# A change to a kernel

A Trainium2 kernel in raw Bass. Each change is traced through the code before it is run; then its result is given, and at the end why.

## The inputs

From the reference program:

~~~python
D_MODEL = 1024
BATCH = 1
SEQ = 256
DEPTH = 2
BRANCH_WIDTH = D_MODEL // 2
N_BRANCH = 3
POOL_WINDOWS = (2, 4, 8, 16)
POOL_GROUPS = len(POOL_WINDOWS)
POOL_WIDTH = BRANCH_WIDTH
POOL_GROUP_DIM = POOL_WIDTH // POOL_GROUPS
DA_HEAD_DIM = 64
DA_WIDTH = BRANCH_WIDTH
DA_HEADS = DA_WIDTH // (2 * DA_HEAD_DIM)
Q_BLOCK = 128
REL_BUCKETS = 32
REL_MAX_DIST = 128
RW_WIDTH = BRANCH_WIDTH
RW_HEAD_DIM = 64
RW_HEADS = RW_WIDTH // RW_HEAD_DIM
DECAY_RANK = 64
ICLR_RANK = 64
GATE_RANK = 128
RW_LOW = 2 * DECAY_RANK + 2 * ICLR_RANK + GATE_RANK
RW_SHIFT_WIDTH = 3 * RW_WIDTH + RW_LOW
RW_SPLITS = [RW_WIDTH, 2 * RW_WIDTH, 3 * RW_WIDTH,
             3 * RW_WIDTH + 2 * DECAY_RANK, 3 * RW_WIDTH + 2 * DECAY_RANK + 2 * ICLR_RANK]
GN_EPS = 64e-5
IN_SPLITS = [POOL_WIDTH, POOL_WIDTH + DA_WIDTH, POOL_WIDTH + 2 * DA_WIDTH,
             POOL_WIDTH + 3 * DA_WIDTH, POOL_WIDTH + 3 * DA_WIDTH + RW_SHIFT_WIDTH]
D_FF = 4 * D_MODEL
LN_EPS = 1e-5
GRID_W = 64
def setup_inputs(seed=0):
    out = dict(first_inputs(seed))
    for name, value in second_inputs(seed + 1).items():
        if name != "x":
            out[name + "_2"] = value
    return out
def setup_inputs(seed=0):
    import zlib
    import numpy as np
    out = dict(_drawn_inputs(seed))
    spreads = {}
    factors = {'ln0_b': 3.689,
     'pool_scale': 8.0,
     'da_lambda': 3.172,
     'da_subln_g': 8.0,
     'rw_w2': 8.0,
     'rw_a0': 8.0,
     'rw_k_k': 8.0,
     'rw_k_a': 8.0,
     'rw_r_k': 2.945,
     'rw_gn_g': 8.0,
     'rw_gn_b': 27.86,
     'b_gate': 8.0,
     'ln1_b': 3.308,
     'ln2_b': 3.36,
     'ada_b_2': 3.361,
     'norm_mix_g_2': 2.691,
     'attn_sinks_2': 64.0,
     'ssm_conv_b_2': 24.165,
     'ssm_D_2': 129.488,
     'ssm_norm_g_2': 3.747,
     'norm_ffn_g_2': 2.74}
    for name, (base, spread) in spreads.items():
        noise = np.random.default_rng([zlib.crc32(name.encode()), seed]).standard_normal(out[name].shape)
        drawn = base * np.exp(spread * noise) if base else spread * noise
        out[name] = __import__('jax').numpy.asarray(drawn.astype(out[name].dtype))
    for name, factor in factors.items():
        out[name] = (out[name] * factor).astype(out[name].dtype)
    return out
~~~

## The kernel

This version passes the check below. Parts that the changes do not touch are left out, as marked.

~~~python
from contextlib import ExitStack
import math
import numpy as np
import concourse.bass as bass
import concourse.mybir as mybir
F32 = mybir.dt.float32
ALU = mybir.AluOpType
ACT = mybir.ActivationFunctionType
AX = mybir.AxisListType
P = 128
T = 256
NT = T // P
# ... lines 13 to 26 left out
LEVELS = 6
NSLOT = 4
SLAB = 2048
NBANK = 8
HB = 64
C_ID, C_ONE, C_BON, C_MSK, C_LVL, C_SCN, C_POOL, C_IDC, C_SEL = 0, 128, 256, 384, 896, 1664, 2176, 4224, 4288
# ... lines 33 to 40 stand in the diff
POOL_WINDOWS = (2, 4, 8, 16)
EPS2 = 1e-6
NHQ, NKV = 16, 4
QD = NHQ * 64
FF2 = 2816
NF2 = FF2 // P
# ... lines 47 to 58 left out
def build(nc, io):
    with ExitStack() as ctx:
        MEM = ctx.enter_context(nc.sbuf_tensor("MEM", [P, 53200], F32))
        PS = ctx.enter_context(nc.psum_tensor("PS", [P, NBANK, 512], F32))
        sems = {}
        def S(name):
            if name not in sems:
                sems[name] = ctx.enter_context(nc.semaphore(name))
            return sems[name]
        cursor = [0]
        def mem(*shape, at=None):
            n = int(np.prod(shape))
            if at is None:
                at = cursor[0]
                cursor[0] += n
            assert at + n <= 53200, (at, n)
            ap = MEM[:, at:at + n]
            if len(shape) == 2:
                ap = ap.rearrange("p (a b) -> p a b", b=shape[1])
            elif len(shape) == 3:
                ap = ap.rearrange("p (a b c) -> p a b c", b=shape[1], c=shape[2])
            elif len(shape) == 4:
                ap = ap.rearrange("p (a b c d) -> p a b c d", b=shape[1], c=shape[2], d=shape[3])
            elif len(shape) == 5:
                ap = ap.rearrange("p (a b c d e) -> p a b c d e", b=shape[1], c=shape[2], d=shape[3], e=shape[4])
            return ap
        RING = mem(NSLOT, SLAB)
        CST = mem(5248)
        XTOK = mem(NT, D)
        XT = mem(KT, T)
# ... lines 89 to 94 stand in the diff
        GTE = mem(KT, T, at=cursor[0] - 2 * D)
        MRG = mem(KT, T)
        YA = mem(4, T)
        YB = mem(4, T)
        keep = cursor[0]
# ... lines 100 to 105 left out
        part = cursor[0]
# ... lines 107 to 117 left out
        ZT = mem(NZ, T + 2, at=part)
        SIG = mem(2, 4, T, at=part)
        CS = mem(2, 4, T, at=part + 2048)
        ZS = mem(NZ, T, at=part + 4096)
        KKT = mem(4, T, at=part + 7936)
# ... lines 123 to 129 stand in the diff
        UC = [mem(4, HB, at=part + GRP * i + 2560) for i in range(2)]
        UT = [mem(4, HB, at=part + GRP * i + 2816) for i in range(2)]
        UM = [mem(2, 4, HB, at=part + GRP * i + 3072) for i in range(2)]
        BKT = [mem(4, P, at=part + GRP * i + 4096) for i in range(2)]
        RH = [mem(4, 64, at=part + GRP * i + 4608) for i in range(2)]
        SA = [mem(4, 64, at=part + GRP * i + 4864) for i in range(2)]
        ST = mem(2, 4, 64, at=part + 2 * GRP)
        OH = mem(512, at=part)
        BV = mem(1024, at=part + 1024)
        FLIP = mem(P, at=part + 512)
        RB = mem(4, at=part + 700)
        BRAW = mem(NH1, NT, T, at=part + 2048)
# ... lines 142 to 220 left out
        ident = CST[:, C_ID:C_ID + P]
        bones = CST[:, C_BON:C_BON + P]
        MSK = CST[:, C_MSK:C_MSK + 512].rearrange("p (d n) -> p d n", d=2)
        LVL = CST[:, C_LVL:C_LVL + 2 * LEVELS * HB].rearrange("p (d m n) -> p d m n", d=2, m=LEVELS)
# ... lines 225 to 243 left out
        ACC = mem(9, 2, 512, at=part)
        AROW = mem(256, at=part + 9216)
        assert part + 12032 <= 53200
        LAMT = SM[:, 144:160]
        DLP = mem(DEPTH, 4, 64, at=part + 4096 + 2048)
        DLT = mem(DEPTH, 2, 64, at=part + 4096 + 2048 + 512)
# ... lines 250 to 252 left out
        tiles_in = {}
        n_read = {"act": 0, "dve": 0}
        eaten = {"act": 0, "dve": 0}
        def filled(eng, by, key):
            n, who, rv, bank = prods[key]
            assert who == by, key
            eaten[by] += 1
            assert eaten[by] == rv, ("consumed out of order", key, eaten[by], rv)
            eng.wait_ge(S("bank_filled"), n + 1)
            return PS[:, bank, :]
        def peek(eng, key):
            n, who, rv, bank = prods[key]
            eng.wait_ge(S("bank_filled"), n + 1)
            return PS[:, bank, :]
        def bank_of(key):
            return PS[:, prods[key][3], :]
        def emptied(eng, key):
            n, who, rv, bank = prods[key]
            eng.wait_ge(S("bank_read_by_" + who), rv)
# ... lines 272 to 293 left out
        def _(pe):
# ... lines 295 to 417 left out
            def ada_turned(n):
# ... lines 419 to 422 left out
                for j in range(2):
                    ins = pe.transpose(bank[:, j * P:(j + 1) * P], AROW[:, j * P:(j + 1) * P], ident)
# ... lines 425 to 427 left out
            def turn_normed_tile(n, t, banks):
                pe.wait_ge(S("rms_normed"), normed_before[3] + t + 1)
                for half, bank in enumerate(banks):
                    for k in range(4):
                        kk = 4 * half + k
                        ins = pe.transpose(bank[:, k * P:(k + 1) * P], XN[:, t, kk * P:(kk + 1) * P], ident)
# ... lines 434 to 436 left out
            def turn_tile(n, t, banks):
                pe.wait_ge(S("ln_tile_done"), NT * n + t + 1)
                for half, bank in enumerate(banks):
                    for k in range(4):
                        kk = 4 * half + k
                        ins = pe.transpose(bank[:, k * P:(k + 1) * P], XTOK[:, t, kk * P:(kk + 1) * P], ident)
# ... lines 443 to 456 left out
            for l in range(DEPTH):
# ... lines 458 to 508 left out
                def turn_p(h):
                    pe.wait_ge(S("attn_weights"), NT * (NH1 * l + h + 1))
                    bank = take(("pT", l, h), "act")
                    for k in range(NT):
                        for q in range(NT):
                            ins = pe.transpose(bank[:, k * T + q * P:k * T + (q + 1) * P], AT[:, (NT * h + q) % 4, k * P:(k + 1) * P], ident)
# ... lines 515 to 524 left out
                def turn_o(h):
                    pe.wait_ge(S("attn_normed"), NH1 * l + h + 1)
                    bank = take(("yb", l, h), "dve")
                    for q in range(NT):
                        ins = pe.transpose(bank[:, q * P:(q + 1) * P], OT[:, h % 2, q, :], ident)
# ... lines 530 to 597 left out
                def fill(tiles):
                    while tiles:
                        tiles -= next(gate_run)
                def slot(pair, name):
                    tiles_in[l, pair, name] = sum(next(gate_run) for _ in range(FILL_SLOT[name][pair]))
# ... lines 603 to 620 left out
                fill(FILL_LORA)
                pe.wait_ge(S("z_shifted"), NZ * (l + 1))
                for t in range(NT):
                    bank = take(("vtk", l, t), "act")
                    for c in range(4):
                        ins = pe.transpose(bank[:, c * P:(c + 1) * P], ZS[:, 8 + c, t * P:(t + 1) * P], ident)
# ... lines 627 to 631 left out
                fill(FILL_DECAY)
# ... lines 633 to 636 left out
                def scores(g, part):
                    d, c, wave, inst = instances(g)
                    pe.wait_ge(S("rwkv_scaled"), 2 * l + 2)
                    banks = [take((("sl", "sk")[part], l, g, half), "dve") for half in range(2)]
                    for j in range(2):
                        for half in range(2):
                            i, ct, pb, h = inst[2 * j + half]
                            rhs = KR[pb:pb + 64, d, ct, c, :, :].rearrange("p a b -> p (a b)")
                            ins = pe.matmul(banks[half][:, 256 * j:256 * j + 256], BK[pb:pb + 64, d, ct, c, part, :], rhs, start=True, stop=True)
                            if j == 1:
                                done(ins)
                def keys_turned(g):
                    d, c, wave, inst = instances(g)
                    bank = take(("bkt", l, g), "act")
                    for j in range(2):
                        for b in range(2):
                            ins = pe.transpose(bank[:, (2 * j + b) * P:(2 * j + b + 1) * P], BK[:, d, inst[2 * j][1], c, b, :], ident)
                    done(ins)
                def keys_flipped(g):
                    i2 = g % 2
                    emptied(pe, ("sl", l, g, 1))
# ... lines 658 to 664 stand in the diff
                    banks = [take(key, by) for key in keys]
                    for i in range(4):
                        for g, bank in zip(gs, banks):
                            for o in halves:
                                to = HB - o if g % 2 else o
                                ins = pe.matmul(bank[to:to + HB, i * HB:(i + 1) * HB], left(g)[o:o + HB, i, :], right(g)[o:o + HB, i, :], start=True, stop=True)
                            if i == 3:
                                done(ins)
                def level_z(gs, m):
                    for g in gs:
                        pe.wait_ge(S("level_masked"), 2 * (LEVELS - 1) * (4 * l + g // 2) + 2 * (m - 1) + g % 2 + 1)
                        if m == 1:
                            pe.wait_ge(S("inverse_begun"), 8 * l + g + 1)
                        else:
                            emptied(pe, ("dx", l, g, m - 1))
                    four_blocks(gs, [("Z", l, g, m) for g in gs], "act", lambda g: UM[g % 2][:, m % 2, :, :], lambda g: UC[g % 2])
                def level_x(gs, m):
                    for g in gs:
                        emptied(pe, ("Z", l, g, m))
                        if m > 1:
# ... lines 685 to 690 stand in the diff
                        emptied(pe, ("dxt", l, g, LEVELS - 1))
                    banks = [take(("W", l, g), "act") for g in gs]
# ... lines 693 to 699 stand in the diff
                def cross_right(gs):
                    for g in gs:
                        emptied(pe, ("W", l, g))
                    banks = [take(("XO", l, g), "act") for g in gs]
                    for i in range(4):
# ... lines 705 to 711 stand in the diff
                def right_side(g):
                    i2 = g % 2
                    d, c, wave, inst = instances(g)
                    emptied(pe, ("sk", l, g, 1))
                    if wave == 1:
                        emptied(pe, ("st", l, g - 4))
                    banks = [take(("rh", l, g, half), "act") for half in range(2)]
                    o = [banks[i % 2][:, (i // 2) * 64:(i // 2 + 1) * 64] for i in range(4)]
                    for half in range(2):
                        for i, ct, pb, h in inst[half::2]:
                            ins = pe.matmul(o[i], AK[i2][:, i, 0:P], VTK[:, c, 64 * h:64 * h + 64], start=i < 2, stop=wave == 0 and i >= 2)
                        if wave == 0:
                            done(ins)
                    if wave == 1:
                        for i, ct, pb, h in inst:
                            ins = pe.matmul(o[i], KR[pb:pb + 64, d, ct, c, 0, :], ST[pb:pb + 64, d, ct, :], start=False, stop=i >= 2)
                            if i >= 2:
                                done(ins)
                def solve(g):
                    i2 = g % 2
                    emptied(pe, ("XO", l, g))
# ... lines 733 to 739 stand in the diff
                    d, c, wave, inst = instances(g)
                    emptied(pe, ("sa", l, g))
                    if wave == 0:
                        bank = take(("st", l, g), "dve")
                        for i, ct, pb, h in inst:
                            o = bank[pb:pb + 64, (i // 2) * 64:(i // 2) * 64 + 64]
                            pe.matmul(o, BKT[i2][:, 2 * (i // 2), pb:pb + 64], SA[i2][:, i, :], start=True, stop=False)
                            ins = pe.matmul(o, BKT[i2][:, 2 * (i // 2) + 1, pb:pb + 64], VTK[:, c, 64 * h:64 * h + 64], start=False, stop=True)
                        done(ins)
# ... lines 749 to 782 stand in the diff
                    cross_right(gs)
                    slot(pair, "XO")
                    for g in gs:
                        solve(g)
                    slot(pair, "sa")
                    for g in gs:
                        outputs(g)
                fill(FILL_IN_PAIRS - sum(v for (ll, _, _), v in tiles_in.items() if ll == l))
# ... lines 791 to 795 left out
                fill(FILL_MEAN)
# ... lines 797 to 800 left out
                fill(FILL_VAR)
# ... lines 802 to 838 left out
            def gate_rows(n, l, which, streams):
                pe.wait_ge(S("mods_ready" if l else "gains_ready"), 1)
                for t in range(streams):
                    for half in range(2):
                        bank = take(("gr", n, t, half), "act")
                        for k in range(4):
                            g = MODF[:, l, t, which, 4 * half + k:4 * half + k + 1].to_broadcast([P, P])
                            ins = pe.matmul(bank[:, k * P:(k + 1) * P], g, ident, start=True, stop=True)
# ... lines 847 to 856 left out
            def seven_products(w, c0, l, kind, s):
# ... lines 858 to 876 left out
                def x_summed(step):
                    if n in firsts:
                        pe.wait_ge(S("x_summed"), 3 * firsts.index(n) + step)
# ... lines 880 to 892 left out
            def down_sevens(w):
                x, y = slice(0, T), slice(T, 2 * T)
                for half in range(2):
                    mine = [i for i in range(len(DOWN7)) if DOWN7[i][0] == half]
                    for group in [[i] for i in mine[:-2]] + [mine[-2:]]:
# ... lines 898 to 906 left out
                        for name in DOWN_BANKS:
# ... lines 908 to 926 left out
                            elif name == "p4":
# ... lines 928 to 935 left out
            def down_narrow(w):
# ... lines 937 to 939 left out
                for half in range(2):
                    mine = [i for i in range(len(NARROW)) if NARROW[i][0] == half]
                    for group in [[i] for i in mine[:-2]] + [mine[-2:]]:
# ... lines 943 to 951 left out
                        for name in ("p1", "p6", "p7", "p5", "p4", "p2", "p3") if last else ("p1", "p2", "p3", "p6", "p7", "p5", "p4"):
# ... lines 953 to 972 left out
                            elif name == "p4":
# ... lines 974 to 979 left out
            def gate_by_tile(l):
# ... lines 981 to 984 left out
                def part(c, t):
# ... lines 986 to 990 left out
                part(0, 0)
                part(1, 0)
                turn_normed_tile(3, 1, later)
                for half, bank in enumerate(rows):
                    for k in range(4):
                        g = MODF[:, l, 0, 5, 4 * half + k:4 * half + k + 1].to_broadcast([P, P])
                        ins = pe.matmul(bank[:, k * P:(k + 1) * P], g, ident, start=True, stop=True)
# ... lines 998 to 1000 left out
                for c in range(2):
                    done(part(c, 1))
# ... lines 1003 to 1155 left out
            for i in range(16, 24, 2):
# ... lines 1157 to 1159 left out
                if i == 20:
                    pe.wait_ge(S("dt_ready"), 1)
                    bank = take(("tk",), "act")
                    for n, (src, lo) in enumerate(((CUM, 0), (DT, 0), (WS, 0))):
                        for t in range(NT):
                            ins = pe.transpose(bank[:, (2 * n + t) * 64:(2 * n + t + 1) * 64], src[0:64, lo + t * P:lo + (t + 1) * P], ident[0:64, 0:64])
# ... lines 1166 to 1233 left out
        def _(act):
# ... lines 1235 to 1242 left out
            def copy(key, out, view=lambda b: b, func=ACT.Copy, **kw):
                b = filled(act, "act", key)
                act.activation(out, view(b), func, **kw).then_inc(S("bank_read_by_act"), 1)
# ... lines 1246 to 1256 left out
            def squares2(n, tiles=None):
                for t in tiles or RMS_TILES[n]:
                    if n:
                        act.wait_ge(S("x_tiled"), tiled_at[n, t])
                    elif t < NT:
# ... lines 1262 to 1265 left out
            def gate_rows(n, streams):
                for t in range(streams):
                    for half in range(2):
                        copy(("gr", n, t, half), GR[:, t, 512 * half:512 * half + 512])
# ... lines 1270 to 1287 left out
            for l in range(DEPTH):
                act.wait_ge(S("const_loaded"), 32)
                for t in range(NT):
                    turned(2 * l, t)
                    if t:
                        copy(("u", l, 1, 0), UTK[:, 0, 256:512], lambda b: b[:, 0:256])
                    if l == 0 and t == 0:
                        copy("bvec", BV[0:NH1, 0:512], lambda b: b[0:NH1, 0:512])
# ... lines 1296 to 1300 left out
                    if l and t == 0:
                        emptied(act, ("mod", 24 * (l - 1)))
                        copy(("modrow", 24 * (l - 1) + 18), AROW, lambda b: b[:, 0:256])
                    for s in range(1 + t):
                        copy(("u", l, s, t), UTK[:, t, 256 * s:256 * s + 256], lambda b: b[:, 0:256])
# ... lines 1306 to 1310 left out
                for h in range(NH1):
                    copy(("q", l, h), QT[:, h, :], lambda b: b[:, 0:T], scale=0.125)
                for h in (1, 3):
                    copy(("k", l, h), KTT[:, h, :], lambda b: b[:, 0:T])
                for s in range(2):
                    for t in range(NT):
                        copy(("v", l, s, t), VA[:, t, 256 * s:256 * s + 256], lambda b: b[:, 0:256])
# ... lines 1318 to 1333 left out
                def p_turned(h):
                    copy(("pT", l, h), PT[:, h % 2, :, :].rearrange("p a b -> p (a b)"))
# ... lines 1336 to 1369 left out
                for d in range(2):
                    for c in range(4):
                        copy(("dec", l, d, c), SIG[:, d, c, :], lambda b: b[:, 0:T], ACT.Sigmoid, bias=PV[:, l, V_W0 + 4 * d + c:V_W0 + 4 * d + c + 1])
                for d in range(2):
                    for c in range(4):
                        copy(("icl", l, d, c), IC[:, d, c, :], lambda b: b[:, 0:T], ACT.Sigmoid, bias=PV[:, l, V_A0 + 4 * d + c:V_A0 + 4 * d + c + 1])
                emptied(act, ("yb", l, NH1 - 1))
                for c in range(4):
                    copy(("gat", l, c), GT[:, c, :], lambda b: b[:, 0:T])
                root(2 * l + 1)
                def gate_work():
                    for n in range(3):
                        for c in range(8):
                            if n:
                                act.wait_ge(S("gated"), 24 * l + 8 * (n - 1) + c + 1)
                            elif c == 0:
                                act.wait_ge(S("x_gained"), NT * (2 * l + 1))
                            copy(("gl", l, n, c), GTE[:, c, :], lambda b: b[:, 0:T], ACT.Sigmoid, bias=PV[:, l, V_BG + 8 * n + c:V_BG + 8 * n + c + 1])
# ... lines 1388 to 1392 left out
                def fill(tiles):
                    for _ in range(tiles):
                        next(gate_run)
# ... lines 1396 to 1399 left out
                    act.activation(KR[:, d, :, :, 1, :], lay(CS[:, d, :, :]), ACT.Exp, scale=-KAPPA).then_inc(S("decay_exp"), 1)
                    act.activation(BK[:, d, :, :, 0, :], lay(CS[:, d, :, :]), ACT.Exp, scale=KAPPA).then_inc(S("decay_exp"), 1)
                    act.activation(BK[:, d, :, :, 1, :], lay(CS[:, d, :, :]), ACT.Exp, scale=KAPPA).then_inc(S("decay_exp"), 1)
                fill(FILL_LORA)
                for t in range(NT):
# ... lines 1405 to 1427 stand in the diff
                        q = HB - HB * (g % 2)
                        copy(("W", l, g), flat(ZI[g % 2][q:q + HB, :, :]), lambda b: b[q:q + HB, 0:256])
# ... lines 1430 to 1436 stand in the diff
                        copy(("sa", l, g), flat(SA[g % 2][:, :, :]), lambda b: b[:, 0:256])
                    slot("sa")
                fill(FILL_IN_PAIRS - sum(v for (ll, _, _), v in tiles_in.items() if ll == l))
                fill(FILL_MEAN)
                root(2 * l + 2)
                fill(FILL_VAR)
                for t in range(NT):
                    turned(2 * l + 1, t)
                for f in range(DFF // P):
                    copy(("up", l, f), HID[:, f, :], lambda b: b[:, 0:T], ACT.Relu)
# ... lines 1447 to 1454 left out
                copy(("modrow", first), AROW, lambda b: b[:, 0:256])
                if l == DEPTH - 1:
# ... lines 1457 to 1459 left out
                    peek(act, ("mod", first))
                    copy(("modrow", first + 18), AROW, lambda b: b[:, 0:256])
# ... lines 1462 to 1468 left out
            def feed_forward_sevens(l):
# ... lines 1470 to 1484 left out
                for f in range(2):
                    copy(("fg", l, f), HID2[:, f, 0:2 * tn], lambda b: b[:, 0:2 * tn], ACT.Silu)
# ... lines 1487 to 1495 left out
                for half in range(2):
                    if l == 0:
                        if half:
                            emptied(act, ("p2", 0))
                        copy(("p1", half), D1[:, :, :].rearrange("p a n -> p (a n)"))
                    else:
                        if half:
                            emptied(act, ("n", 4, 0))
                        copy(("n", 0, half), N1, lambda b: b[:, 0:T])
            copy(("v2", 2), VV[:, 2, :], lambda b: b[:, 0:T])
            squares2(0, (1,))
            copy(("v2", 3), VV[:, 3, :], lambda b: b[:, 0:T])
# ... lines 1508 to 1536 left out
            for n in range(7):
# ... lines 1538 to 1541 left out
                if n == 6:
                    copy(("v2", 0), VV[:, 0, :], lambda b: b[:, 0:T])
                if n >= 2:
                    shifted(n - 2)
            for i in range(2, NHQ + 4):
                if i < NHQ:
                    exps2(i)
                if i == 2:
                    copy(("v2", 1), VV[:, 1, :], lambda b: b[:, 0:T])
# ... lines 1551 to 1557 left out
                if 2 <= i < NHQ + 2:
                    h = i - 2
                    for j in range(2):
                        if j == 0 and h >= 3:
                            peek(act, ("o2", h - 3))
                        copy(("px", h, j), PXTS[h % 3][:, 2 * j:2 * j + 2, :].rearrange("p a b -> p (a b)"))
                    copy(("pc", h), PCTS[h % 3].rearrange("p a b -> p (a b)"))
# ... lines 1565 to 1577 left out
            def conv_out(p):
# ... lines 1579 to 1586 left out
                elif i < 24:
# ... lines 1588 to 1633 left out
            def cb_copy(g):
                if g >= 2:
                    act.wait_ge(S("gg_ready"), 2 * (g - 1))
                copy(("cb", g), CBT[:, g % 2, :, :].rearrange("p a b -> p (a b)"))
            def z_silu(c):
                if c >= 4:
                    act.wait_ge(S("ys_squared"), c // 2 - 1)
                copy(("z2", c), ZZ[:, c % 4, :], lambda b: b[:, 0:T], ACT.Silu)
            cb_copy(0)
            for g in range(NG + 1):
                conv_out(15 + 2 * g)
                if g < NG:
                    act.wait_ge(S(f"group_sums{g % 2}"), 16 * (g // 2 + 1))
                    if g >= 2:
                        peek(act, ("ys", g - 2, 1))
# ... lines 1649 to 1660 left out
                if g >= 1:
                    z_silu(2 * g - 2)
                    if g >= 3:
                        peek(act, ("yo", g - 3, 1))
                    copy(("h0", g - 1), H0[:, (g - 1) % 2, :, :].rearrange("p a b -> p (a b)"))
# ... lines 1666 to 1683 left out
        def _(dve):
# ... lines 1685 to 1689 left out
            def read(ins):
                ins.then_inc(S("bank_read_by_dve"), 1)
# ... lines 1692 to 1702 left out
            def settle():
                dve.wait_ge(S("bank_read_by_dve"), eaten["dve"])
# ... lines 1705 to 1796 left out
            def residual(name, l, half, t):
# ... lines 1798 to 1800 left out
                settle()
# ... lines 1802 to 1820 left out
            for l in range(DEPTH):
                link(dve.scalar_tensor_tensor(LAM[:, l:l + 1], LAMT[:, 4 + 2 * l + 1:4 + 2 * l + 2], -lam_init(l), LAMT[:, 4 + 2 * l:4 + 2 * l + 1],
                                              ALU.add, ALU.subtract))
            dve.nop().then_inc(S("derived"), 1)
            dve.wait_ge(S("tables_loaded"), 16)
            for l in range(DEPTH):
# ... lines 1827 to 1832 left out
                if l == 0:
# ... lines 1834 to 1836 left out
                    settle()
# ... lines 1838 to 1847 left out
                def maxes(h):
                    if h >= 2:
                        dve.wait_ge(S("attn_weights"), NT * (NH1 * l + h - 1))
                    for m in range(2):
# ... lines 1852 to 1854 left out
                        settle()
# ... lines 1856 to 1913 left out
                def decays(d):
# ... lines 1915 to 1919 left out
                    dve.tensor_tensor(SIG[:, d, :, :], CS[:, d, :, :], SIG[:, d, :, :], ALU.subtract).then_inc(S("decay_summed"), 1)
                def branch_tiles(n):
                    for c in range(8):
# ... lines 1923 to 1927 left out
                        else:
                            read(dve.tensor_tensor(GTE[:, c, :], b[:, 0:T], GTE[:, c, :], ALU.mult))
                            settle()
# ... lines 1931 to 1939 left out
                def fill(tiles):
                    for _ in range(tiles):
                        next(gate_run)
# ... lines 1943 to 1945 left out
                settle()
# ... lines 1947 to 1957 left out
                fill(FILL_LORA)
# ... lines 1959 to 1979 left out
                scaled(1)
                dve.wait_ge(S("rwkv_scaled"), 2 * l + 2)
                fill(FILL_DECAY)
                eye = IDC.unsqueeze(1).to_broadcast([P, 4, HB])
                def masked(name, to, g):
# ... lines 1985 to 1994 stand in the diff
                    emptied(dve, ("ut", l, g))
                    if g % 2:
                        for o in (0, HB):
                            ins = dve.tensor_tensor(XI[1][HB - o:2 * HB - o, :, :], UT[1][o:o + HB, :, :],
                                                    LVL[o:o + HB, 1, 0, :].unsqueeze(1).to_broadcast([HB, 4, HB]), ALU.mult)
                    else:
# ... lines 2001 to 2052 stand in the diff
                        ch = d if wave == 0 else 1 - d
                        if wave == 0:
                            b = filled(dve, "dve", ("st", l, g))
                            dve.tensor_scalar(ST[:, d, 2 * hh, :], b[:, 0:64], WC[:, d, 2 * hh:2 * hh + 1], None, ALU.mult)
                            read(dve.tensor_scalar(ST[:, d, 2 * hh + 1, :], b[:, 64:128], WC[:, d, 2 * hh + 1:2 * hh + 2], None, ALU.mult))
                        b = filled(dve, "dve", ("y", l, g))
                        o = YC[:, 2 * hh:2 * hh + 2, ch * P:(ch + 1) * P]
                        bv = b[:, 0:2 * P].rearrange("p (c n) -> p c n", c=2)
                        if wave == 0:
                            read(dve.tensor_copy(o, bv))
                        else:
                            read(dve.tensor_tensor(o, o, bv, ALU.add))
                settle()
                dve.nop().then_inc(S("y_summed"), 1)
                fill(FILL_IN_PAIRS - sum(v for (ll, _, _), v in tiles_in.items() if ll == l))
# ... lines 2068 to 2070 left out
                settle()
                fill(FILL_MEAN)
# ... lines 2073 to 2076 left out
                settle()
                fill(FILL_VAR)
# ... lines 2079 to 2101 left out
                if l == DEPTH - 1:
                    settle()
# ... lines 2104 to 2114 left out
                peek(dve, ("modrow", 24 * l))
# ... lines 2116 to 2141 left out
            settle()
# ... lines 2143 to 2145 left out
            def residual2(name, l, tiles, n):
                if n < 3:
                    gains(n + 1)
                for half in range(2):
                    for t in range(tiles):
# ... lines 2151 to 2157 left out
                        settle()
# ... lines 2159 to 2171 left out
            def x_sums(tn):
                settle()
                b11, b12, b21, b22 = [XT2[:, k:k + 4, t:t + tn] for k in (0, 4) for t in (0, tn)]
                q = lambda i: XSUM[:, i, :, 0:tn]
                link(dve.tensor_tensor(q(0), b12, b11, ALU.subtract))
                x_steps[0] += 1
                dve.tensor_tensor(q(1), b22, q(0), ALU.subtract).then_inc(S("x_summed"), 1)
                dve.wait_ge(S("x_summed"), 3 * x_steps[0] - 2)
                dve.tensor_tensor(q(2), b22, b12, ALU.subtract).then_inc(S("x_summed"), 1)
                dve.tensor_tensor(q(3), b21, q(1), ALU.subtract).then_inc(S("x_summed"), 1)
            def weights(i):
# ... lines 2183 to 2187 left out
                dve.tensor_tensor(q(2), a11, a21, ALU.subtract)
                link(dve.tensor_tensor(q(0), a21, a22, ALU.add))
                link(dve.tensor_tensor(q(1), q(0), a11, ALU.subtract))
                dve.tensor_tensor(q(3), a12, q(1), ALU.subtract).then_inc(S("w_summed"), 1)
            def joined(i, outs, ahead):
# ... lines 2193 to 2198 left out
                settle()
# ... lines 2200 to 2213 left out
                settle()
            def feed_forward_sevens(l):
# ... lines 2216 to 2225 left out
                for i in FFN7[l]:
# ... lines 2227 to 2231 left out
                    if up:
# ... lines 2233 to 2244 left out
                        dve.tensor_tensor(a21, a11, a21, ALU.subtract)
                        link(dve.tensor_tensor(s2, s1, a11, ALU.subtract))
                        dve.tensor_tensor(s4, a12, s2, ALU.subtract).then_inc(S("hid2_done"), 1)
# ... lines 2248 to 2253 left out
            def narrow_weights(i):
# ... lines 2255 to 2257 left out
                if i >= 2:
                    if NARROW_LAST[i - 2]:
                        peek(dve, ("n", 3, NARROW[i - 2][0]))
# ... lines 2261 to 2265 left out
                dve.tensor_tensor(q(2), b22, b12, ALU.subtract)
                link(dve.tensor_tensor(q(0), b12, b11, ALU.subtract))
                link(dve.tensor_tensor(q(1), b22, q(0), ALU.subtract))
                dve.tensor_tensor(q(3), b21, q(1), ALU.subtract).then_inc(S("narrow_summed"), 1)
            def narrow_joined(n):
# ... lines 2271 to 2279 left out
                for i, (half, k0, m) in enumerate(NARROW):
                    if k0 + m == NF2:
# ... lines 2282 to 2286 left out
                        settle()
# ... lines 2288 to 2320 left out
            def down_weights(i):
# ... lines 2322 to 2335 left out
                dve.tensor_tensor(q(3), b21, q(1), ALU.subtract).then_inc(S("down_summed"), 1)
# ... lines 2337 to 2577 left out
        def _(pool):
# ... lines 2579 to 2612 left out
            for l in range(DEPTH):
                for h in range(NH1):
                    power(RMS[:, NT * h:NT * h + NT])
                for pair in range(4):
                    for m in range(1, LEVELS):
                        for g in (2 * pair, 2 * pair + 1):
                            d, i2 = g % 2, g % 2
# ... lines 2620 to 2686 left out
            for s in range(NF2 // 2):
# ... lines 2688 to 2693 left out
                pool.tensor_tensor(s2, s1, a11, ALU.subtract).then_inc(S("hid_sum_step"), 1)
                pool.wait_ge(S("hid_sum_step"), 2 * s + 2)
                pool.tensor_tensor(s4, a12, s2, ALU.subtract).then_inc(S("hid2_done"), 1)
# ... lines 2697 to 2806 left out
~~~

## The check

Each version is built for the chip and then run in the instruction-level simulator with its race detector on. The run must end, and the outputs must be finite and agree with the reference within bounds. A version can fail by a data race, a semaphore race, a deadlock, NaN or inf, wrong values, a read of memory that it has not written, or a refusal by the build. The simulator fills memory that was never written with NaN and refuses most reads of bytes that still belong to an earlier tile. The race detector takes semaphore waits and drains, with what follows from them, as order. Queue order serves between TensorE's matmuls and transposes, except in the row-tile case below; on another engine it does not order a compute instruction's write after an earlier compute instruction's read, whatever the distance. It also counts as data races, when nothing orders them, two engines on one PSUM bank and 32-partition quadrant, reads included; two matmuls from different row tiles of one tiling mode into one bank and quadrant; and two Pool instructions in which different Q7 cores both read or both write the same 16 partitions, the cores being counted from each operand's start partition. A wait on an engine's compute instruction covers its earlier compute instructions. Most reads of SBUF or PSUM bytes last written under another tensor's name are refused, padding included.

## Change 1, to the kernel above

~~~diff
--- before.py
+++ after.py
@@ -33,8 +33,10 @@
 NCST = 4352
 FILL_LORA, FILL_DECAY, FILL_MEAN, FILL_VAR = 4, 10, 1, 5
 FILL_IN_PAIRS = 40 - FILL_LORA - FILL_DECAY - FILL_MEAN - FILL_VAR
-FILL_SLOT = {"mask": (1, 1, 3, 3), "begin": (6, 6, 6, 6), ("z", 1): (3,) * 4, ("z", 2): (0,) * 4, ("z", 3): (0,) * 4, ("z", 4): (2,) * 4, ("z", 5): (2,) * 4,
-             ("x", 1): (0,) * 4, ("x", 2): (2,) * 4, ("x", 3): (2,) * 4, ("x", 4): (2,) * 4, ("x", 5): (2,) * 4, "W": (2,) * 4, "XO": (2,) * 4, "sa": (2, 2, 2, 2)}
+FILL_SLOT = {"mask": (4, 0, 0, 0), "begin": (10, 0, 0, 0),
+             ("z", 1): (2, 4, 4, 4), ("z", 2): (0, 0, 0, 0), ("z", 3): (0, 0, 0, 0), ("z", 4): (0, 0, 0, 0), ("z", 5): (4, 4, 4, 4),
+             ("x", 1): (0, 0, 0, 0), ("x", 2): (0, 4, 4, 0), ("x", 3): (0, 0, 0, 0), ("x", 4): (0, 4, 4, 4), ("x", 5): (4, 4, 4, 4),
+             "W": (4, 4, 4, 4), "XO": (2, 2, 2, 4), "sa": (2, 4, 4, 4)}
 V_MP, V_MN, V_W0, V_A0, V_KK, V_KA, V_RK, V_GG, V_GB, V_PS, V_BG, V_SG = 0, 15, 30, 38, 46, 50, 54, 58, 62, 66, 70, 94
 V_LN = 95
 NPV = 127
@@ -89,6 +91,7 @@
         SM = mem(400)
         PV2 = mem(NPV2)
         PV = mem(DEPTH, NPV)
+        LW_AT = cursor[0]
         LW = mem(4, BW)
         BIAS = mem(NH1, NT, T)
         ROWS = mem(2, D)
@@ -123,7 +126,7 @@
         IC = mem(2, 4, T, at=part + 8960)
         TMP = mem(4, T, at=part + 11008)
         GRP = 5120
-        AB = [mem(4, 256, at=part + GRP * i) for i in range(2)]
+        AB = [mem(4, 256, at=part + GRP * i) for i in range(2)] + [mem(4, 256, at=LW_AT + 1024 * i) for i in range(2)]
         AK = [mem(4, 256, at=part + GRP * i + 1024) for i in range(2)]
         XI = [mem(4, HB, at=part + GRP * i + 2048) for i in range(2)]
         ZI = [mem(4, HB, at=part + GRP * i + 2304) for i in range(2)]
@@ -658,7 +661,7 @@
                     bank = take(("ut", l, g), "act")
                     for i in range(4):
                         for o in (0, HB):
-                            ins = pe.matmul(bank[o:o + HB, i * HB:(i + 1) * HB], AB[i2][o:o + HB, i, o:o + HB], ident[o:o + HB, o:o + HB],
+                            ins = pe.matmul(bank[o:o + HB, i * HB:(i + 1) * HB], AB[g % 4][o:o + HB, i, o:o + HB], ident[o:o + HB, o:o + HB],
                                             start=True, stop=True)
                     done(ins)
                 def four_blocks(gs, keys, by, left, right, halves=(0, HB)):
@@ -685,6 +688,10 @@
                             emptied(pe, ("dxt", l, g, m - 1))
                     four_blocks(gs, [("dx", l, g, m) for g in gs], "dve", lambda g: XI[g % 2], lambda g: ZI[g % 2])
                 def level_xt(gs, m):
+                    for g in gs:
+                        emptied(pe, ("Z", l, g, m))
+                        if m > 1:
+                            emptied(pe, ("dxt", l, g, m - 1))
                     four_blocks(gs, [("dxt", l, g, m) for g in gs], "dve", lambda g: ZI[g % 2], lambda g: XI[g % 2], (0, HB) if m < LEVELS - 1 else (0,))
                 def cross_left(gs):
                     for g in gs:
@@ -693,7 +700,7 @@
                     for i in range(4):
                         for g, bank in zip(gs, banks):
                             i2, o = g % 2, HB * (g % 2)
-                            ins = pe.matmul(bank[HB - o:2 * HB - o, i * HB:(i + 1) * HB], AB[i2][o:o + HB, i, HB - o:2 * HB - o], XI[i2][o:o + HB, i, :],
+                            ins = pe.matmul(bank[HB - o:2 * HB - o, i * HB:(i + 1) * HB], AB[g % 4][o:o + HB, i, HB - o:2 * HB - o], XI[i2][o:o + HB, i, :],
                                             start=True, stop=True)
                             if i == 3:
                                 done(ins)
@@ -705,7 +712,7 @@
                         for g, bank in zip(gs, banks):
                             i2, o = g % 2, HB * (g % 2)
                             q = HB - o
-                            ins = pe.matmul(bank[o:o + HB, i * HB:(i + 1) * HB], ZI[i2][q:q + HB, i, :], AB[i2][q:q + HB, i, q:q + HB],
+                            ins = pe.matmul(bank[o:o + HB, i * HB:(i + 1) * HB], ZI[i2][q:q + HB, i, :], AB[g % 4][q:q + HB, i, q:q + HB],
                                             start=True, stop=True)
                             if i == 3:
                                 done(ins)
@@ -733,7 +740,7 @@
                     emptied(pe, ("rh", l, g, 1))
                     bank = take(("sa", l, g), "act")
                     for i in range(4):
-                        ins = pe.matmul(bank[:, i * 64:(i + 1) * 64], AB[i2][:, i, 0:P], RH[i2][:, i, :], start=True, stop=True)
+                        ins = pe.matmul(bank[:, i * 64:(i + 1) * 64], AB[g % 4][:, i, 0:P], RH[i2][:, i, :], start=True, stop=True)
                     done(ins)
                 def outputs(g):
                     i2 = g % 2
@@ -749,34 +756,43 @@
                     bank = take(("y", l, g), "dve")
                     o = [bank[64 * (i % 2):64 * (i % 2) + 64, (i // 2) * P:(i // 2 + 1) * P] for i in range(4)]
                     for i, ct, pb, h in inst:
-                        pe.matmul(o[i], SA[i2][:, i, :], AB[i2][:, i, P:2 * P], start=i < 2, stop=False)
+                        pe.matmul(o[i], SA[i2][:, i, :], AB[g % 4][:, i, P:2 * P], start=i < 2, stop=False)
                         ins = pe.matmul(o[i], VTK[:, c, 64 * h:64 * h + 64], AK[i2][:, i, P:2 * P], start=False, stop=wave == 0 and i >= 2)
                     if wave == 1:
                         for i, ct, pb, h in inst:
                             ins = pe.matmul(o[i], ST[pb:pb + 64, d, ct, :], KR[pb:pb + 64, d, ct, c, 1, :], start=False, stop=i >= 2)
                     done(ins)
                 spin[:] = [0, NBANK - 2]
+                for g in (0, 1):
+                    scores(g, 0)
+                slot(0, "mask")
+                for g in (0, 1):
+                    keys_flipped(g)
+                slot(0, "begin")
                 for pair in range(4):
                     gs = (2 * pair, 2 * pair + 1)
-                    for g in gs:
-                        scores(g, 0)
-                    if pair < 2:
-                        for g in gs:
-                            keys_turned(g)
-                    slot(pair, "mask")
-                    keys_flipped(gs[0])
-                    scores(gs[0], 1)
-                    keys_flipped(gs[1])
-                    slot(pair, "begin")
+                    follow = (2 * pair + 2, 2 * pair + 3) if pair < 3 else ()
                     for m in range(1, LEVELS):
                         level_z(gs, m)
-                        if m in (2, 3):
-                            right_side(gs[m - 2])
+                        if m == 2 and pair < 2:
+                            for g in gs:
+                                keys_turned(g)
+                        if m in (3, 4):
+                            right_side(gs[m - 3])
+                        if m == LEVELS - 1:
+                            for g in follow:
+                                keys_flipped(g)
                         slot(pair, ("z", m))
-                        level_x(gs, m)
-                        level_xt(gs, m)
-                        if m == 1:
-                            scores(gs[1], 1)
+                        if m == LEVELS - 1:
+                            level_xt(gs, m)
+                            level_x(gs, m)
+                        else:
+                            level_x(gs, m)
+                            level_xt(gs, m)
+                        if m in (1, 2):
+                            scores(gs[m - 1], 1)
+                        if m in (3, 4) and follow:
+                            scores(follow[m - 3], 0)
                         slot(pair, ("x", m))
                     cross_left(gs)
                     slot(pair, "W")
@@ -1405,23 +1421,28 @@
                     copy(("vtk", l, t), VTK[:, t, :])
                 fill(FILL_DECAY)
                 flat = lambda a: a.rearrange("p a b -> p (a b)")
+                slot = lambda name: fill(tiles_in[l, pair, name])
+                def flipped(gs):
+                    for g in gs:
+                        copy(("ut", l, g), flat(UT[g % 2][:, :, :]), lambda b: b[:, 0:256])
+                pair = 0
+                slot("mask")
+                flipped((0, 1))
+                slot("begin")
                 for pair in range(4):
                     gs = (2 * pair, 2 * pair + 1)
-                    slot = lambda name: fill(tiles_in[l, pair, name])
-                    if pair < 2:
-                        for g in gs:
-                            copy(("bkt", l, g), flat(BKT[g % 2][:, :, :]))
-                    slot("mask")
-                    for g in gs:
-                        copy(("ut", l, g), flat(UT[g % 2][:, :, :]), lambda b: b[:, 0:256])
-                    slot("begin")
                     for m in range(1, LEVELS):
                         for g in gs:
                             copy(("Z", l, g, m), flat(ZI[g % 2][:, :, :]), lambda b: b[:, 0:256])
-                        if m in (2, 3):
-                            g = gs[m - 2]
+                        if m == 2 and pair < 2:
+                            for g in gs:
+                                copy(("bkt", l, g), flat(BKT[g % 2][:, :, :]))
+                        if m in (3, 4):
+                            g = gs[m - 3]
                             for half in range(2):
                                 copy(("rh", l, g, half), RH[g % 2][:, half:4:2, :], lambda b: b[:, 0:P].rearrange("p (a b) -> p a b", a=2), scale=-1.0)
+                        if m == LEVELS - 1 and pair < 3:
+                            flipped((2 * pair + 2, 2 * pair + 3))
                         slot(("z", m))
                         slot(("x", m))
                     for g in gs:
@@ -1430,7 +1451,7 @@
                     slot("W")
                     for g in gs:
                         o = HB * (g % 2)
-                        copy(("XO", l, g), AB[g % 2][o:o + HB, :, HB - o:2 * HB - o],
+                        copy(("XO", l, g), AB[g % 4][o:o + HB, :, HB - o:2 * HB - o],
                              lambda b: b[o:o + HB, 0:256].rearrange("p (i n) -> p i n", i=4), scale=-1.0)
                     slot("XO")
                     for g in gs:
@@ -1985,10 +2006,10 @@
                     mk = MSK[:, g % 2, :].unsqueeze(1).to_broadcast([P, 2, 256])
                     for half in range(2):
                         b = filled(dve, "dve", (name, l, g, half))
-                        read(dve.tensor_tensor(to[g % 2][:, half:4:2, :], b.rearrange("p (a n) -> p a n", a=2), mk, ALU.mult))
+                        read(dve.tensor_tensor(to[g % len(to)][:, half:4:2, :], b.rearrange("p (a n) -> p a n", a=2), mk, ALU.mult))
                 def begin_left(g):
                     for o in (0, HB):
-                        ins = dve.tensor_tensor(UC[g % 2][o:o + HB, :, :], AB[g % 2][o:o + HB, :, o:o + HB],
+                        ins = dve.tensor_tensor(UC[g % 2][o:o + HB, :, :], AB[g % 4][o:o + HB, :, o:o + HB],
                                                 LVL[o:o + HB, 1 - g % 2, 0, :].unsqueeze(1).to_broadcast([HB, 4, HB]), ALU.mult)
                     return ins
                 def begin_right(g):
@@ -2001,52 +2022,67 @@
                         ins = dve.tensor_tensor(XI[0][:, :, :], UT[0][:, :, :], LVL[:, 0, 0, :].unsqueeze(1).to_broadcast([P, 4, HB]), ALU.mult)
                     link(ins)
                     dve.tensor_tensor(XI[g % 2][:, :, :], eye, XI[g % 2][:, :, :], ALU.subtract).then_inc(S("inverse_begun"), 1)
-                for pair in range(4):
-                    gs = (2 * pair, 2 * pair + 1)
-                    slot = lambda name: fill(tiles_in[l, pair, name])
+                slot = lambda name: fill(tiles_in[l, pair, name])
+                def begin_lefts(gs):
                     for g in gs:
-                        masked("sl", AB, g)
-                    settle()
-                    slot("mask")
-                    for g in gs:
+                        emptied(dve, ("sl", l, g, 1))
                         ins = begin_left(g)
                     link(ins)
                     for g in gs:
                         dve.tensor_tensor(UC[g % 2][:, :, :], eye, UC[g % 2][:, :, :], ALU.subtract)
-                    for g in gs:
-                        begin_right(g)
-                    masked("sk", AK, gs[0])
-                    slot("begin")
+                def finer(g):
+                    b = filled(dve, "dve", ("dx", l, g, m))
+                    bv = b[:, 0:256].rearrange("p (i n) -> p i n", i=4)
+                    u = UC[g % 2]
+                    if m == 1:
+                        dve.wait_ge(S("inverse_begun"), 8 * l + g + 1)
+                    if m < LEVELS - 1:
+                        read(dve.tensor_tensor(u[:, :, :], u[:, :, :], bv, ALU.subtract))
+                    else:
+                        dve.tensor_tensor(AB[g % 4][0:HB, :, 0:HB], u[0:HB, :, :], bv[0:HB, :, :], ALU.subtract)
+                        read(dve.tensor_tensor(AB[g % 4][HB:P, :, HB:P], u[HB:P, :, :], bv[HB:P, :, :], ALU.subtract))
+                def finer_turned(g):
+                    b = filled(dve, "dve", ("dxt", l, g, m))
+                    bv = b[:, 0:256].rearrange("p (i n) -> p i n", i=4)
+                    x = XI[g % 2]
+                    if m == LEVELS - 1:
+                        peek(dve, ("dx", l, g, m))
+                        o = HB * (g % 2)
+                        ins = dve.tensor_tensor(x[o:o + HB, :, :], x[0:HB, :, :], bv[o:o + HB, :, :], ALU.subtract)
+                    elif g % 2:
+                        for o in (0, HB):
+                            ins = dve.tensor_tensor(x[o:o + HB, :, :], x[o:o + HB, :, :], bv[HB - o:2 * HB - o, :, :], ALU.subtract)
+                    else:
+                        ins = dve.tensor_tensor(x[:, :, :], x[:, :, :], bv, ALU.subtract)
+                    read(ins)
+                pair = 0
+                for g in (0, 1):
+                    masked("sl", AB, g)
+                slot("mask")
+                begin_lefts((0, 1))
+                for g in (0, 1):
+                    begin_right(g)
+                slot("begin")
+                for pair in range(4):
+                    gs = (2 * pair, 2 * pair + 1)
+                    follow = (2 * pair + 2, 2 * pair + 3) if pair < 3 else ()
                     for m in range(1, LEVELS):
                         slot(("z", m))
-                        for g in gs:
-                            u = UC[g % 2]
-                            b = filled(dve, "dve", ("dx", l, g, m))
-                            bv = b[:, 0:256].rearrange("p (i n) -> p i n", i=4)
-                            if m == 1:
-                                dve.wait_ge(S("inverse_begun"), 8 * l + g + 1)
-                            if m < LEVELS - 1:
-                                read(dve.tensor_tensor(u[:, :, :], u[:, :, :], bv, ALU.subtract))
-                            else:
-                                dve.tensor_tensor(AB[g % 2][0:HB, :, 0:HB], u[0:HB, :, :], bv[0:HB, :, :], ALU.subtract)
-                                read(dve.tensor_tensor(AB[g % 2][HB:P, :, HB:P], u[HB:P, :, :], bv[HB:P, :, :], ALU.subtract))
-                        for g in gs:
-                            b = filled(dve, "dve", ("dxt", l, g, m))
-                            bv = b[:, 0:256].rearrange("p (i n) -> p i n", i=4)
-                            x = XI[g % 2]
-                            if m == LEVELS - 1:
-                                o = HB * (g % 2)
-                                ins = dve.tensor_tensor(x[o:o + HB, :, :], x[0:HB, :, :], bv[o:o + HB, :, :], ALU.subtract)
-                            elif g % 2:
-                                for o in (0, HB):
-                                    ins = dve.tensor_tensor(x[o:o + HB, :, :], x[o:o + HB, :, :], bv[HB - o:2 * HB - o, :, :], ALU.subtract)
-                            else:
-                                ins = dve.tensor_tensor(x[:, :, :], x[:, :, :], bv, ALU.subtract)
-                            read(ins)
-                        if m == 1:
-                            masked("sk", AK, gs[1])
+                        for step in (finer_turned, finer) if m == LEVELS - 1 else (finer, finer_turned):
+                            for g in gs:
+                                step(g)
+                        if m in (1, 2):
+                            masked("sk", AK, gs[m - 1])
+                        if m in (3, 4) and follow:
+                            masked("sl", AB, follow[m - 3])
                         slot(("x", m))
-                    for name in ("W", "XO", "sa"):
+                    if follow:
+                        begin_lefts(follow)
+                    slot("W")
+                    for g in follow:
+                        peek(dve, ("W", l, g - 2))
+                        begin_right(g)
+                    for name in ("XO", "sa"):
                         slot(name)
                     for g in gs:
                         d, hh, wave = g % 2, (g // 2) % 2, g // 4
~~~

### Trace

1. Hunks in order.
- FILL_SLOT has new step counts per slot.
- LW_AT records the start of LW.
- AB grows to four buffers, two of them at LW_AT.
- keys_flipped, cross_left, cross_right, solve and outputs index `AB[g % 4]`.
- level_xt gains waits on Z and dxt.
- The PE pair loop is software-pipelined: sl and ut of the next pair move into m=3, 4 and 5, bkt to m=2, rh to m=3 and 4, sk to m=1 and 2. At m=5 xt is issued before x.
- ACT gets the matching order.
- DVE gets `begin_lefts`, `finer` and `finer_turned`. The m=5 order is reversed, the settle after sl is dropped, and begin_right moves after slot W.

2. FILL_SLOT sums. Old: 8+24+28+32+8+8+8 = 116. New: 4+10+14+16+8+12+16+16+10+14 = 120. The PE `slot` records completed tiles, and ACT and DVE consume `tiles_in`, so they follow whatever PE did. The trailing fill takes the rest of the 20. The body of gate_run is left out, so a tile's step count cannot be checked. 120 over 20 is six a tile, which is consistent with a rest of zero.

3. Does consumption order match production, as `filled` asserts? For DVE, PE produces sl0, sl1. Each m then gives dx, dx, dxt, dxt, reversed at m=5. sk follows at m=1 and 2, and the next pair's sl at m=3 and 4. After that come st and y. DVE reads in that order, with `(finer_turned, finer)` at m=5. For ACT it is ut, ut; Z, Z; bkt at m=2; rh at m=3 and 4; ut of the next pair at m=5; W, XO, sa. PE matches. In pair 3 `follow` is empty on all sides. The assertion holds.

4. Can the m=5 `peek(dve, ("dx", l, g, m))` deadlock? PE issues Z, ut, the slot, dxt, then dx. The dx banks need earlier readers. Before dxt in the rotation stand Z and ut, which ACT reads with no dependence on DVE's dxt read. With six rotating banks, dx reuses banks read by ACT in pairs 0 to 2; in pair 3, without ut, it reuses those of dxt at m=4, whose DVE reads level_xt already waits for. No cycle is visible. The peek is also needed: PE's dx reads XI while finer_turned overwrites it, and the peek orders that pair.

5. Are the new AB buffers reused safely? sl(4) writes AB[0] at pair 1, m=3. The last reader, outputs(0), is an earlier PE instruction than sl(4)'s matmul, and DVE waits for that fill. Covered. AB[2] and AB[3] lie on LW's 4*BW words. BW and the DMA that reloads LW for the next layer are left out, so neither overflow into BIAS nor a reload overlap can be decided here.

6. UT for the next pair: ACT overwrites UT at m=5 while Pool reads it for UM. PE's Z(5) waits `level_masked` at the m=5 count, and ut is issued after that, so the Pool reads are over. DVE's earlier begin_right read is covered by `inverse_begun`, on which Z(1) waits. Closed.

7. XI for the next pair: begin_right is preceded by `peek(dve, ("W", l, g - 2))`. W's matmul is the last reader of XI, and it waited for the dxt read. Closed.

8. UC for the next pair: begin_lefts(2,3) writes UC[0] and UC[1]. The last readers are Z(5) on PE, covered by the fill of dx(5), and DVE's own finer at m=5: `dve.tensor_tensor(AB[g % 4][0:HB, :, 0:HB], u[0:HB, :, :], ...)`. What orders the write after that read? Its only wait is `emptied(dve, ("sl", l, g, 1))`, which counts reads made at m=3 and 4, before finer(5). DVE queue order does not serve for a write after a read. Before the change, settle() stood ahead of begin_left. Only a gate tile with a settle in slot ("x",5) could cover it. Whether each of pairs 0 to 2 completes one there depends on the hidden gate_run; at six steps a tile, pair 1 runs from step 48 to 52 and completes none. This is a likely data race on UC.

9. The m=5 reversal on the AB diagonal. finer at m=5 writes AB[g%4][0:64,:,0:64] and [64:128,:,64:128], then increments bank_read_by_dve for dx. Which PE wait precedes cross_right's read `AB[g % 4][q:q + HB, i, q:q + HB]`? cross_left waits `emptied(pe, ("dxt", l, g, LEVELS - 1))`. Formerly dx was read before dxt, so that value covered finer's AB writes. Now the DVE counts run dxt(g0)=r, dxt(g1)=r+1, dx(g0)=r+2, dx(g1)=r+3. Waiting for r+1 leaves the two finer pairs outstanding.

10. Could something else supply r+2 or r+3? cross_right waits only `emptied(pe, ("W", l, g))`, an ACT count. ACT's W copy waits for PE's fill, and that rests on dxt alone. The XO bank is the remaining chance. With six rotating banks the sequence dxt, dxt, dx, dx, W, W, XO, XO puts XO on the dxt banks, so its take asks for r and r+1. With eight banks it would be older still. take itself is left out, but `spin[:] = [0, NBANK - 2]` suggests six. Slot "W" fills run before cross_right, and their takes concern earlier gate tiles; they might happen to cover some pairs. Pair 3 has the same pattern.

11. The effect on silicon would be stale UC-derived blocks in AB: the diagonal still holds the masked scores until finer writes. The detector sees a DVE write and a PE read of the same SBUF bytes unordered. This is met at pair 0 of layer 0, before any output is compared. solve also reads `AB[g % 4][:, i, 0:P]`, after XO and rh, with no dx wait either.

12. Remaining: right_side waits for sk(g,1), and masked sk at m=1 and 2 precedes it. AK, BKT and RH are overwritten only after PE reads that precede the fills. Operand shapes are unchanged in kind. PSUM banks still go through take and read.

13. Weighing: order assertions, XI and UT close. Two holes of the same kind remain. The AB diagonal lost its cover when dx and dxt swapped, and the UC rewrite lost its settle. The first rests on printed waits on nearly every schedule. The forecast is a data race in SBUF.

Verdict before the run: it fails with a data race (chance of passing: 12 in 100).

### Result

The version failed with a data race.

~~~text
RaceCondition: Single-core race (core 0)
WRITE(MEM) without proper synchronization with prior op READ(MEM) which is DVE instruction #241, but this WRITE is only synchronized with DVE instructions through #238.
Prior Instruction I-13756 : DVE TensorTensor wait:S[bank_filled]>=166 out=[dt.float32@MEM_set+41040:[[53200, 64], [256, 4], [1, 64]]] in=[dt.float32@MEM_set+43600:[[53200, 64], [1, 256]], dt.float32@PS_set+1024:[[4096, 64], [1, 256]]] op=AluOpType.subtract 
Current Instruction I-13762 : DVE TensorTensor wait:S[bank_read_by_dve]>=66 out=[dt.float32@MEM_set+43600:[[53200, 64], [1, 256]]] in=[dt.float32@MEM_set+18512:[[53200, 64], [256, 4], [1, 64]], dt.float32@MEM_set+9472:[[53200, 64], [0, 4], [1, 64]]] op=AluOpType.mult 
~~~

## Trying a fix

Step 8 found it: I-13756 is `finer(0)` reading UC[0] at 43600, and I-13762 is `begin_left(2)` rewriting it after count 66 only. A `settle()` before `begin_lefts(follow)` restores that order. Step 9's missing wait on dx in `cross_right` is mended too.

~~~diff
--- before.py
+++ after.py
@@ -708,4 +708,5 @@
                     for g in gs:
                         emptied(pe, ("W", l, g))
+                        emptied(pe, ("dx", l, g, LEVELS - 1))
                     banks = [take(("XO", l, g), "act") for g in gs]
                     for i in range(4):
@@ -2078,4 +2079,5 @@
                         slot(("x", m))
                     if follow:
+                        settle()
                         begin_lefts(follow)
                     slot("W")
~~~

`settle()` counts both dx reads of level 5, so UC is free when `begin_left` writes it. The PE wait puts both halves of `finer` ahead of the diagonal read of AB. Neither wait needs later work, so a deadlock is unlikely. What remains is the space under LW: its size and its reload for the next layer are left out, and a clash there could have been hidden by the first race. Chance of passing: 77 in 100.

The patched version passed the check.

The pass, in the simulator and not on a chip, confirms that the `UC` race is gone and that no fault under LW was hidden behind it. It does not prove the `cross_right` hunk, which no run tested alone. The patch cures the fault for the check. `settle()` waits for all earlier DVE bank reads, a little wider than the two dx reads needed, and the pipelining stays. The doubt about LW was a guess at left-out lines.

## Why change 1 failed

The deciding rule is the check's own: on any engine but TensorE, queue order does not order a compute instruction's write after an earlier compute instruction's read. Before the change, a `settle()` after `masked("sl", AB, g)` protected the write to `UC`. On a chip this pair is likely unharmed: the Trainium skill's PSUM page calls the VectorE queue strict FIFO, and three more subtractions stand in between.

On a chip. Only the checker objects to this; by the code and the pages no harm to the result on a chip follows (not run).

The trace in hindsight. The trace's forecast of a data race was right, and step 8 decided it. It left open whether a gate tile's settle would cover the pair, and "six steps a tile" rested on left-out code; the message closes that for the reported pair.

Step 13 ranked the AB diagonal first, while the run reported `UC`. By the printed waits the AB diagonal of steps 9 to 11 is a second hole, but the message does not report it, and the left-out take and gate tiles could still cover it. The patched version closes it with a wait on dx in `cross_right`.

Step 5 left LW's size and reload open; the pass settles them for the simulator. Step 10 rested on the unseen take, and so does the claim of step 11 that `solve` has no dx wait either: with the six-bank rotation of step 10, the bank taken for `sa` would be the one that dx used, and its take would supply that wait.

To carry over. When software pipelining removes a `settle()` or swaps two steps whose reads are counted on one semaphore, recompute for each reused buffer whether the remaining wait value includes its last reader or writer, even on the same Vector queue.
